# A change to a kernel

A Trainium2 kernel in raw Bass. Each change is traced through the code before it is run; then its result is given, and at the end why.

## The inputs

From the reference program:

~~~python
D_MODEL = 1024
BATCH = 1
SEQ = 512
DEPTH = 2
GRID_W = 64
CTX_LEN = 256
N_MIXERS = 2
N_HEADS = 16
QK_NOPE_DIM = 64
QK_ROPE_DIM = 32
V_HEAD_DIM = 64
Q_LORA_RANK = 512
KV_LORA_RANK = 256
ROPE_THETA = 10000.0
Q_BLOCK = 128
CONV_WIDTH = 31
N_EXPERTS = 64
TOP_K = 6
N_GROUPS = 8
TOPK_GROUPS = 4
EXPERT_DIM = 256
SHARED_DIM = 256
ROUTED_SCALE = 2.5
EXPERT_BLOCK = 128
NORM_EPS = 1e-6
kernel_name = "hybrid_mla_conformer_moe_dit"
_drawn_inputs = setup_inputs
def setup_inputs(seed: int = 0) -> dict:
    key = jax.random.key(seed)
    ks = iter(jax.random.split(key, 40))
    f32 = jnp.float32
    D = D_MODEL
    n_mla = (DEPTH + N_MIXERS - 1) // N_MIXERS
    n_conv = DEPTH // N_MIXERS
    def nrm(shape, scale):
        return jax.random.normal(next(ks), shape, f32) * scale
    def gain(shape):
        return 1.0 + nrm(shape, 0.1)
    return {
        "x": nrm((BATCH, SEQ, D), 1.0),
        "c": nrm((BATCH, D), 1.0),
        "ctx": nrm((BATCH, CTX_LEN, D), 1.0),
        "c_ctx": nrm((D,), 1.0),
        "mod_w": nrm((DEPTH, D, 6 * D), 0.5 * D ** -0.5),
        "mod_b": nrm((DEPTH, 6 * D), 0.02),
        "norm_mix_w": gain((DEPTH, D)),
        "norm_ffn_w": gain((DEPTH, D)),
        "mla_wq_a": nrm((n_mla, D, Q_LORA_RANK), D ** -0.5),
        "mla_q_norm": gain((n_mla, Q_LORA_RANK)),
        "mla_wq_b": nrm((n_mla, Q_LORA_RANK, N_HEADS * (QK_NOPE_DIM + QK_ROPE_DIM)), Q_LORA_RANK ** -0.5),
        "mla_wkv_a": nrm((n_mla, D, KV_LORA_RANK + QK_ROPE_DIM), D ** -0.5),
        "mla_kv_norm": gain((n_mla, KV_LORA_RANK)),
        "mla_wkv_b": nrm((n_mla, KV_LORA_RANK, N_HEADS * (QK_NOPE_DIM + V_HEAD_DIM)), KV_LORA_RANK ** -0.5),
        "mla_wo": nrm((n_mla, N_HEADS * V_HEAD_DIM, D), (N_HEADS * V_HEAD_DIM) ** -0.5),
        "conv_pw1_w": nrm((n_conv, D, 2 * D), D ** -0.5),
        "conv_pw1_b": nrm((n_conv, 2 * D), 0.02),
        "conv_dw_w": nrm((n_conv, CONV_WIDTH, D), CONV_WIDTH ** -0.5),
        "conv_dw_b": nrm((n_conv, D), 0.02),
        "conv_norm_w": gain((n_conv, D)),
        "conv_norm_b": nrm((n_conv, D), 0.02),
        "conv_pw2_w": nrm((n_conv, D, D), D ** -0.5),
        "conv_pw2_b": nrm((n_conv, D), 0.02),
        "router_w": nrm((DEPTH, D, N_EXPERTS), D ** -0.5),
        "router_bias": nrm((DEPTH, N_EXPERTS), 0.01),
        "exp_w1": nrm((DEPTH, N_EXPERTS, D, EXPERT_DIM), D ** -0.5),
        "exp_w3": nrm((DEPTH, N_EXPERTS, D, EXPERT_DIM), D ** -0.5),
        "exp_w2": nrm((DEPTH, N_EXPERTS, EXPERT_DIM, D), EXPERT_DIM ** -0.5),
        "shared_w1": nrm((DEPTH, D, SHARED_DIM), D ** -0.5),
        "shared_w3": nrm((DEPTH, D, SHARED_DIM), D ** -0.5),
        "shared_w2": nrm((DEPTH, SHARED_DIM, D), SHARED_DIM ** -0.5),
        "final_norm_w": gain((D,)),
    }
def setup_inputs(seed=0):
    import zlib
    import numpy as np
    out = dict(_drawn_inputs(seed))
    spreads = {}
    factors = {'conv_pw1_b': 4.622, 'conv_dw_b': 3.816, 'conv_norm_b': 4.478, 'conv_pw2_b': 3.299}
    for name, (base, spread) in spreads.items():
        noise = np.random.default_rng([zlib.crc32(name.encode()), seed]).standard_normal(out[name].shape)
        drawn = base * np.exp(spread * noise) if base else spread * noise
        out[name] = __import__('jax').numpy.asarray(drawn.astype(out[name].dtype))
    for name, factor in factors.items():
        out[name] = (out[name] * factor).astype(out[name].dtype)
    return out
~~~

## The kernel

This version passes the check below. Parts that the changes do not touch are left out, as marked.

~~~python
import concourse.bass as bass
from concourse import mybir
import numpy as np
from contextlib import ExitStack
D = 1024
T = 512
C = 256
H = 16
NOPE, ROPE, VD = 64, 32, 64
QL, KVL = 512, 256
E = 64
K = 6
G = 8
TOPG = 4
F = 256
TAPS = 31
PAD = TAPS // 2
DC = D // 128
TT = T // 128
# ... lines 20 to 22 left out
ROUTED = 2.5
CAP = T
BLOCKS = CAP // 128
XMAX = T * K // 128
# ... lines 27 to 44 left out
def build(nc, xT_d, ctxT_d, vec_d, cst_d, mod_w, wq_a, wq_b, wkv_a, wkv_b, wo, pw1, pw2,
          router_w, router_bias, exp_w1, exp_w3, exp_w2, sh_w1, sh_w3, sh_w2, out):
    f32, bf16, i32, u32 = mybir.dt.float32, mybir.dt.bfloat16, mybir.dt.int32, mybir.dt.uint32
    ALU, ACT, AX = mybir.AluOpType, mybir.ActivationFunctionType, mybir.AxisListType
# ... lines 49 to 54 left out
    with ctx:
# ... lines 56 to 60 left out
        def bank(b, n=1):
            return PS[:, b * 512:(b + n) * 512]
# ... lines 63 to 66 left out
        RING = 4
        SLOT = 3 * DC * F
        ring = sb("ring", [128, RING * SLOT])
        work = sb("work", [128, 12800])
# ... lines 71 to 74 left out
        upper_b = sb("upper_b", [128, 128], bf16)
        upto_b = sb("upto_b", [E, E], bf16)
        ones_b = sb("ones_b", [128, 128], bf16)
        chosen_b = sb("chosen_b", [128, TT * E], bf16)
        extra_b = sb("extra_b", [E, 128], bf16)
        zrow = sb("zrow", [128, 512])
        big_i = sb("big_i", [1, E], i32)
        passed_b = sb("passed_b", [E, XMAX], bf16)
# ... lines 83 to 100 left out
        ident = k("ident")
# ... lines 102 to 127 left out
        hM = hT[:, 0:DC * T].rearrange("p (c t) -> p c t", c=DC)
# ... lines 129 to 132 left out
        xgT = [both[:, n * D:(n + 1) * D].rearrange("p (c t) -> p c t", c=DC) for n in range(2)]
        yb = [take(D) for _ in range(2)]
        gate = [take(F) for _ in range(2)]
        act = [take(F) for _ in range(2)]
        actT = [take(F).rearrange("p (k t) -> p k t", k=2) for _ in range(2)]
        hot = both[:, 0:K * TT * E]
        scoreT = yb[0][0:E, 0:T]
        prod = work[:, 0:K * TT * E]
# ... lines 141 to 145 left out
        score = take(TT * E)
# ... lines 147 to 155 left out
        wk = few(K * TT)
        wsum = few(TT)
# ... lines 158 to 162 left out
        rw_sb = hT[:, DC * T:DC * T + DC * E].rearrange("p (c e) -> p c e", c=DC)
# ... lines 164 to 169 left out
        PT_ = T + 2 * PAD
        up = [work[:, n * PT_:(n + 1) * PT_] for n in range(2)]
# ... lines 172 to 189 left out
        den_rdy, dve_step = sem("den_rdy"), sem("dve_step")
# ... lines 191 to 194 left out
        (rw_in, logit_ps, scoreT_rdy, chosen_rdy, pos_ps, rows_rdy, none_rdy, none_set, slots_set,
         score_ps, idx_in, cnt_ps, nbx_rdy, end_ps, passed_rdy, unit_ps, unit_rdy, sh_in, xg_clr) = (
            sem(n) for n in ("rw_in", "logit_ps", "scoreT_rdy", "chosen_rdy", "pos_ps", "rows_rdy", "none_rdy", "none_set", "slots_set",
# ... lines 198 to 200 left out
        col_rdy, xgT_ps, xgT_ev = sem("col_rdy"), sem("xgT_ps"), sem("xgT_ev")
        xg_in = [sem(f"xg_in{s}") for s in range(2)]
        y_out = [sem(f"y_out{s}") for s in range(2)]
        hrow_ps, hrow_sb, comb_used, acc_ps, res_ev = (sem(n) for n in ("hrow_ps", "hrow_sb", "comb_used", "acc_ps", "res_ev"))
        M = []
        for i in range(L):
# ... lines 207 to 209 left out
            m["w_in"] = [sem(f"w_in{i}_{s}") for s in range(RING)]
# ... lines 211 to 251 left out
        def _(sp):
            sp.dma_start(cst[:, :], cst_d).then_inc(cst_in, 16)
            sp.dma_start(vec[:, :], vec_d).then_inc(cst_in, 16)
            sp.dma_start(xT[:, :, :], xT_d).then_inc(x_in, 16)
            sp.dma_start(ctxT, ctxT_d).then_inc(x_in, 16)
            def load_mod(n):
                if n % 12 >= MODBUF:
                    sp.wait_ge(modrow_ps, n - MODBUF + 1)
                j = n % 12
                sp.dma_start(mw[n % MODBUF], mod_w[n // 12, :, j * 512:(j + 1) * 512].rearrange("(c p) f -> p c f", p=128))\
                  .then_inc(modw_in[n % MODBUF], 16)
            def load_moe(i):
                m = M[i]
                sp.dma_start(rw_sb, router_w[i].rearrange("(c p) e -> p c e", p=128)).then_inc(rw_in, 16)
                sp.dma_start(bias_sb[:, :], router_bias[i].partition_broadcast(128)).then_inc(rw_in, 16)
                s = RING - 1
                sp.dma_start(w13(s)[:, 0], sh_w1[i].rearrange("(c p) f -> p c f", p=128)).then_inc(sh_in, 16)
                sp.dma_start(w13(s)[:, 1], sh_w3[i].rearrange("(c p) f -> p c f", p=128)).then_inc(sh_in, 16)
                sp.dma_start(w2(s), sh_w2[i].rearrange("(k p) d -> p k d", p=128)).then_inc(sh_in, 16)
                def expert(e, s, done):
                    sp.dma_start(w13(s)[:, 0], exp_w1[i, e].rearrange("o (p c) f -> p (o c) f", c=DC)).then_inc(done, 16)
                    sp.dma_start(w13(s)[:, 1], exp_w3[i, e].rearrange("o (p c) f -> p (o c) f", c=DC)).then_inc(done, 16)
                    sp.dma_start(w2(s), exp_w2[i, e].rearrange("o (k p) d -> p (o k) d", p=128)).then_inc(done, 16)
                if i == 0:
                    sp.wait_ge(modrow_ps, 24)
                for u in range(RING - 1):
                    expert(ds(u, 1), u, m["w_in"][u])
                sp.wait_ge(m["dn_ps"], TT)
                expert(ds(RING - 1, 1), RING - 1, m["w_in"][RING - 1])
                with nc.sync.Fori(0, E // RING - 1) as g:
                    for r in range(RING):
                        sp.wait_ge(m["dn_ps"], TT + 1 + r + g * RING)
                        expert(ds(g * RING + (RING + r), 1), r, m["w_in"][r])
                sp.wait_ge(unit_rdy, i + 1)
                total = nc.sync.value_load(unit_i[0:1, XMAX:XMAX + 1], min_val=0, max_val=XMAX)
                with nc.sync.If(total > 0):
                    with nc.sync.Fori(0, total) as j:
                        sp.wait_ge(m["dn_ps"], TT + E - 3)
                        sp.wait_ge(m["t_dn"], j + 1)
# ... lines 291 to 294 left out
            sp.dma_start(wqa_sb, wq_a.rearrange("(c p) f -> p c f", p=128)).then_inc(aw_in, 16)
            sp.dma_start(wkva_sb, wkv_a.rearrange("(c p) f -> p c f", p=128)).then_inc(aw_in, 16)
            for n in range(MODBUF, 12):
                load_mod(n)
            sp.wait_ge(modrow_ps, 12)
            sp.dma_start(wqb_sb, wq_b.rearrange("(c p) (h f) -> p c h f", p=128, h=H)).then_inc(bw_in, 16)
            sp.dma_start(wkvb_sb, wkv_b.rearrange("(c p) (h f) -> p c h f", p=128, h=H)).then_inc(bw_in, 16)
            sp.wait_ge(a_ps, len(AG))
            sp.dma_start(wo_sb, wo.rearrange("(c p) f -> p c f", p=128)).then_inc(wo_in, 16)
            sp.wait_ge(pj_ps, 6 * NPAIR)
            for n in range(12, 15):
                load_mod(n)
            sp.wait_ge(o_ps, NPAIR)
            for n in range(15, 24):
# ... lines 309 to 315 stand in the diff
            load_moe(1)
            sp.wait_ge(nrm_out, 8 * (J_FIN + 1))
            sp.dma_start(out, oF).then_inc(out_dn, 16)
            sp.wait_ge(out_dn, 16)
        @block.gpsimd
        def _(pool):
            nc.gpsimd.memset(ones_b[:, :], 1.0).then_inc(pool_cst, 1)
            nc.gpsimd.memset(mean_w[:, :], 1.0 / D).then_inc(pool_cst, 1)
            pool.wait_ge(cst_in, 32)
            nc.gpsimd.tensor_copy(upper_b[:, :], k("upper")).then_inc(pool_cst, 1)
            nc.gpsimd.tensor_copy(upto_b[:, :], k("upto")[0:E, :]).then_inc(pool_cst, 1)
            nc.gpsimd.tensor_copy(tok_i[:, :], k("tok")).then_inc(pool_cst, 1)
            def moe(i):
                m = M[i]
# ... lines 330 to 333 left out
                pool.wait_ge(rows_rdy, i + 1)
# ... lines 335 to 337 left out
                for n in range(K * TT):
                    pool.indirect_dma_start(out=slots[i], out_offset=bass.IndirectOffsetOnAxis(ap=row_i[:, n:n + 1], axis=0),
                                            in_=tok_i[:, n % TT:n % TT + 1], in_offset=None).then_inc(slots_set, 16)
                pool.wait_ge(slots_set, 16 * K * TT * (i + 1))
# ... lines 342 to 346 left out
                def gather(u, n, done):
                    nc.gpsimd.tensor_copy(col_i[:, n:n + 1], idx[:, ds(u, 1)]).then_inc(col_rdy, 1)
                    pool.wait_ge(col_rdy, u + 1 + i * E)
                    nc.gpsimd.tensor_tensor(tick[0:1, 8 * i + 2:8 * i + 3], zero[0:1, 0:1], zero[0:1, 0:1], ALU.add)
                    big = nc.gpsimd.value_load(big_i[0:1, ds(u, 1)], min_val=0, max_val=1)
# ... lines 352 to 355 left out
                    with nc.gpsimd.If(big > 0):
# ... lines 357 to 362 left out
                with nc.gpsimd.Fori(0, E // 2 - 1) as g:
                    for r in range(2):
                        pool.wait_ge(xgT_ps, g * 2 + (1 + r) + i * E)
                        gather(g * 2 + (2 + r), r, xg_in[r])
                pool.wait_ge(xgT_ps, E - 1 + i * E)
                total = nc.gpsimd.value_load(unit_i[0:1, XMAX:XMAX + 1], min_val=0, max_val=XMAX)
                with nc.gpsimd.If(total > 0):
                    with nc.gpsimd.Fori(0, total) as j:
                        pool.wait_ge(m["t_xgT_ps"], j + 1)
                        nc.gpsimd.tensor_tensor(tick[0:1, 8 * i + 3:8 * i + 4], zero[0:1, 0:1], zero[0:1, 0:1], ALU.add)
# ... lines 373 to 375 left out
                        nc.gpsimd.tensor_tensor(tick[0:1, 8 * i + 6:8 * i + 7], zero[0:1, 0:1], zero[0:1, 0:1], ALU.add)
# ... lines 377 to 382 left out
                pool.wait_ge(m["dn_ps"], TT + E)
# ... lines 384 to 386 left out
                for n in range(TT * K):
                    t, q = n // K, n % K
                    if n >= 6:
                        pool.wait_ge(comb_used, n - 5 + i * TT * K)
# ... lines 391 to 394 left out
            for n in range(2):
                pool.dma_start(y_rows[64 * E:ROWS, :].rearrange("(u p) (a d) -> p u a d", p=128, a=2)[:, :, n, :],
                               zrow[:, :].unsqueeze(1).to_broadcast([128, E // 2 + XMAX, 512])).then_inc(zero_out, 16)
            moe(0)
            for c in range(DC):
                for q in range(1, SIDE_TAPS):
# ... lines 401 to 409 left out
                    nc.gpsimd.tensor_tensor(side[c % 2], before, tap_prod[n % 4], ALU.add).then_inc(side_add, 1)
            moe(1)
        @block.scalar
        def _(a):
# ... lines 414 to 443 left out
            def moe(i):
                m = M[i]
                a.wait_ge(logit_ps, i + 1)
                A(scoreT, bank(0)[0:E, :], ACT.Sigmoid).then_inc(scoreT_rdy, 1)
                for t in range(TT):
                    a.wait_ge(hrow_ps, t + 1 + i * TT)
                    if t >= 2:
                        a.wait_ge(hd_out[t % 2], 16 + 32 * i)
                    A(yb[t % 2].rearrange("p (c q) -> p q c", c=DC),
                      bank(1 if t % 2 == 0 else 4, 2).rearrange("p (q c) -> p q c", c=DC), ACT.Copy).then_inc(hrow_sb, 1)
                    a.wait_ge(hrow_sb, t + 1 + i * TT)
                    a.dma_start(h_rows[i][t * 128:(t + 1) * 128, :], yb[t % 2]).then_inc(hd_out[t % 2], 16)
                def silu(w, b, par, big=True):
                    a.wait_ge(m["up_ps"], w + 1)
                    if b:
                        a.wait_ge(m["act_rdy"], w - 1)
                    if big:
                        A(gate[par], bank(6)[:, 0:F], ACT.Silu).then_inc(m["gate_rdy"], 1)
                    else:
                        A(gate[par][64:128], bank(6)[0:64, 0:F], ACT.Silu).then_inc(m["gate_rdy"], 1)
# ... lines 464 to 469 left out
                def store(u, wait_n, par, big):
                    a.wait_ge(m["dn_ps"], u + (TT + 1))
                    if not (isinstance(wait_n, int) and wait_n == 0):
                        a.wait_ge(y_out[par], wait_n + i * 16 * E)
                    if big:
                        A(yb[par], bank(4, 2), ACT.Copy).then_inc(m["y_ev"], 1)
                    else:
                        A(yb[par][:, 0:512], bank(4), ACT.Copy).then_inc(m["y_ev"], 1)
                    a.wait_ge(m["y_ev"], u + (TT + 1))
                    p = 128 if big else 64
                    rows = y_rows[0:p * E, :].rearrange("(p e) d -> p e d", e=E)
                    for half in range(2):
                        src = yb[par][:, half * 512:(half + 1) * 512] if big else yb[par][64 * half:64 * half + 64, 0:512]
                        a.dma_start(rows[:, ds(u, 1), half * 512:(half + 1) * 512].rearrange("p e d -> p (e d)"), src)\
# ... lines 484 to 489 stand in the diff
                for s in range(2):
                    a.wait_ge(hd_out[s], 32 + 32 * i)
                a.wait_ge(unit_rdy, i + 1)
                a.wait_ge(zero_out, 32)
                either(0, lambda big: silu(TT, 1, 0, big))
                a.wait_ge(m["dn_ps"], TT)
                A(acc[:, TT - 1, :], bank(4, 2), ACT.Copy).then_inc(m["y_ev"], 1)
                for u in range(1, 5):
                    either(u, lambda big: silu(TT + u, 1, u % 2, big))
                    either(u - 1, lambda big: store(u - 1, 32 * ((u - 1) // 2), (u - 1) % 2, big))
                with nc.scalar.Fori(1, E // 4 - 1) as g:
                    for r in range(4):
                        either(g * 4 + (1 + r), lambda big: silu(g * 4 + (TT + 1 + r), 1, (1 + r) % 2, big))
                        either(g * 4 + r, lambda big: store(g * 4 + r, g * 64 + 32 * (r // 2), r % 2, big))
                for u in range(E - 3, E):
                    either(u, lambda big: silu(TT + u, 1, u % 2, big))
                    either(u - 1, lambda big: store(u - 1, 32 * ((u - 1) // 2), (u - 1) % 2, big))
                either(E - 1, lambda big: store(E - 1, 32 * ((E - 1) // 2), 1, big))
                a.sem_inc(m["t_yev"], 1)
                a.wait_ge(unit_rdy, i + 1)
                total = nc.scalar.value_load(unit_i[0:1, XMAX:XMAX + 1], min_val=0, max_val=XMAX)
                with nc.scalar.If(total > 0):
                    a.wait_ge(y_out[0], 32 * E // 2 + i * 16 * E)
                    with nc.scalar.Fori(0, total) as j:
                        a.wait_ge(m["t_up"], j + 1)
                        A(gate[0], bank(6)[:, 0:F], ACT.Silu).then_inc(m["t_gate"], 1)
# ... lines 516 to 614 left out
        def _(pe):
            mm, tr = nc.tensor.matmul, nc.tensor.transpose
            pe.wait_ge(pool_cst, 5)
            pe.wait_ge(cs_rdy, 1)
            def mod_columns(n):
                pe.wait_ge(modrow_sb, n + 1)
                for q in range(4):
                    at = 2 * (4 * (n % 12) + q)
                    last = mm(bank(COL_BANK[n])[:, at:at + 2], mrow[n % 12][:, 128 * q:128 * q + 128], k("sel"), start=True, stop=True)
                last.then_inc(modcol_ps, 1)
# ... lines 625 to 634 left out
            def mean(j, c):
# ... lines 636 to 639 left out
                mm(bank(NB)[:, 0:w], mean_w[:, :], sq[:, c % 2, 0:w], start=(c == 0), stop=(c == DC - 1)).then_inc(sq_used, 1)
# ... lines 641 to 680 left out
            def project(m, part):
# ... lines 682 to 699 left out
                elif part < 4:
                    for c in range(4):
                        last = mm(bank(7 if part == 2 else 6), wqb_sb[:, c, 2 * m + part - 2, :], qa[:, c, :],
                                  start=(c == 0), stop=(c == 3))
                else:
                    for j in (range(4) if part == 4 else range(4, 6)):
                        for c in range(2):
                            last = mm(bank(7 if part == 4 else 6)[:, (j % 4) * 128:(j % 4) * 128 + 128],
# ... lines 708 to 710 left out
            def scores(n):
# ... lines 712 to 718 left out
                for c0, w in ((0, 512), (512, 256)):
                    last = mm(bank(2 * (n % 2), 2)[:, c0:c0 + w], qT[m % 2][q][0:96, t * 128:(t + 1) * 128],
                              kT[m % 2][q][0:96, c0:c0 + w], start=True, stop=True)
                last.then_inc(s_ps, 1)
            def turn(n):
# ... lines 724 to 727 left out
                for j in range(6):
                    last = tr(bank(4, 2)[:, j * 128:(j + 1) * 128], P[n % 2][:, j * 128:(j + 1) * 128], ident)
                last.then_inc(pT_ps, 1)
            for n in range(4, 12):
                mod_columns(n)
# ... lines 733 to 739 left out
            for n in range(NS):
# ... lines 741 to 746 left out
                if i8 == 7:
# ... lines 748 to 752 left out
                    for j in range(6):
                        for q in range(2):
                            last = mm(bank(6)[64 * q:64 * q + 64, :], vv[m % 2][:, j, 64 * q:64 * q + 64], pT[:, q, j, :],
                                      start=(j == 0), stop=(j == 5), tile_position=(0, 64 * q), skip_group_check=True)
                    last.then_inc(o_ps, 1)
            pe.wait_ge(o_ev, NPAIR)
            pe.wait_ge(wo_in, 16)
            for n in range(DC):
                mod_chunk(12 + n)
                if n >= 2:
                    pe.wait_ge(wo_ev, n - 1)
                for c in range(DC):
                    last = mm(bank(n % 2), wo_sb[:, c, n * 128:(n + 1) * 128], oT[:, c, :], start=(c == 0), stop=(c == DC - 1))
                last.then_inc(wo_ps, 1)
                if n:
# ... lines 768 to 808 stand in the diff
                    return last
                def up_small(lhs, s):
                    for c in range(DC):
                        for q in range(2):
                            last = mm(bank(6)[64 * q:64 * q + 64, 0:F], lhs(c)[:, 0:64], w13(s)[:, q, c, :], start=(c == 0),
                                      stop=(c == DC - 1), tile_position=(0, 64 * q), skip_group_check=True)
                    return last
                def down_small(par, s):
                    for kk in range(2):
                        for q in range(2):
                            last = mm(bank(4)[64 * q:64 * q + 64, :], actT[par][:, kk, 0:64], w2(s)[:, kk, q * 512:(q + 1) * 512],
                                      start=(kk == 0), stop=(kk == 1), tile_position=(0, 64 * q), skip_group_check=True)
                    return last
                def either(u, emit):
# ... lines 823 to 827 left out
                def down_mm(par, s):
                    for half in range(2):
                        for kk in range(2):
                            last = mm(bank(4 + half), actT[par][:, kk, :], w2(s)[:, kk, half * 512:(half + 1) * 512],
                                      start=(kk == 0), stop=(kk == 1))
                    return last
                def act_tr(par):
                    for kk in range(2):
                        last = tr(bank(7)[:, kk * 128:(kk + 1) * 128], act[par][:, kk * 128:(kk + 1) * 128], ident)
                    return last
                def rows_tr(par):
                    for c in range(DC):
                        last = tr(bank(1, 2)[:, c * 128:(c + 1) * 128], xg[par][:, c * 128:(c + 1) * 128], ident)
                    return last
                def up(w, lhs, s, big=True):
                    pe.wait_ge(m["act_rdy"], w)
                    (up_mm if big else up_small)(lhs, s).then_inc(m["up_ps"], 1)
                def down(w, par, s, big=True):
                    pe.wait_ge(m["actT_ev"], w + 1)
                    pe.wait_ge(m["y_ev"], w)
                    (down_mm if big else down_small)(par, s).then_inc(m["dn_ps"], 1)
                def turn_act(w, par):
                    pe.wait_ge(m["act_rdy"], w + 1)
                    pe.wait_ge(m["actT_ev"], w)
                    act_tr(par).then_inc(m["actT_ps"], 1)
                def turn_rows(u, n_in, par):
# ... lines 854 to 867 stand in the diff
                pe.sem_inc(m["t_xgT_ps"], 1)
                turn_rows(0, 16, 0)
                pe.wait_ge(xgT_ev, 1 + i * E)
                pe.wait_ge(m["w_in"][0], 48)
                either(0, lambda big: up(TT, lambda c: xgT[0][:, c, :], 0, big))
                turn_rows(1, 16, 1)
                down(TT - 1, 1, RING - 1)
                turn_act(TT, 0)
                def unit(u, slot, n_w, n_next, par):
                    w = u + TT
                    pe.wait_ge(xgT_ev, u + 1 + i * E)
                    pe.wait_ge(m["w_in"][slot], n_w)
                    either(u, lambda big: up(w, lambda c: xgT[par][:, c, :], slot, big))
                    if n_next is not None:
                        turn_rows(u + 1, n_next, 1 - par)
                    either(u - 1, lambda big: down(w - 1, 1 - par, (slot - 1) % RING, big))
                    turn_act(w, par)
# ... lines 885 to 889 left out
                either(E - 1, lambda big: down(TT + E - 1, 1, RING - 1, big))
                total = nc.tensor.value_load(unit_i[0:1, XMAX:XMAX + 1], min_val=0, max_val=XMAX)
                with nc.tensor.If(total > 0):
                    with nc.tensor.Fori(0, total) as j:
# ... lines 894 to 897 left out
                        up_mm(lambda c: xgT[0][:, c, :], 0).then_inc(m["t_up"], 1)
# ... lines 899 to 904 left out
                pe.wait_ge(comb_used, TT * K + i * TT * K)
                for c in range(DC):
                    if c >= 2:
                        pe.wait_ge(res_ev, c - 1 + i * DC)
                    for t in range(TT):
                        last = tr(bank(c % 2)[:, t * 128:(t + 1) * 128], acc[:, t, c * 128:(c + 1) * 128], ident)
# ... lines 911 to 917 left out
            for n in range(12, 20):
                mod_columns(n)
# ... lines 920 to 923 left out
            for c in range(DC):
                if c >= 2:
                    pe.wait_ge(u_rdy, c - 1)
                for half in range(2):
                    for kk in range(DC):
                        last = mm(bank(2 * (c % 2) + half), pw1_sb[:, kk, half * D + c * 128:half * D + (c + 1) * 128], hM[:, kk, :],
                                  start=(kk == 0), stop=(kk == DC - 1))
                last.then_inc(glu_ps, 1)
            for c in range(DC):
                pe.wait_ge(cv_rdy, c + 1)
                last = mm(bank(6), mean_w[:, :], conv[:, c, :], start=(c == 0), stop=(c == DC - 1))
# ... lines 935 to 949 left out
        def _(dve):
            V = nc.vector
            step = [0]
            def link(ins, behind=0):
                step[0] += 1
                ins.then_inc(dve_step, 1)
                dve.wait_ge(dve_step, step[0] - behind)
# ... lines 957 to 972 left out
            def norm(j):
                src, dst, w, sc, sh, fn = JOBS[j]
                dve.wait_ge(std_rdy, j + 1)
                V.reciprocal(rs[:, 0:w], rs[:, 0:w]).then_inc(rs_rdy, 1)
                dve.wait_ge(rs_rdy, j + 1)
                for c in range(DC):
                    V.tensor_tensor(dst(c), src(c), rs[:, 0:w], ALU.mult).then_inc(nrm_mul, 1)
# ... lines 980 to 993 left out
            V.tensor_tensor(turned[0][0:32, :], rope_x[0:32, :], k("rope")[0:32, :], ALU.mult)
            link(V.tensor_tensor(turned[1][0:32, :], rope_x[32:64, :], k("rope")[32:64, :], ALU.mult))
            for a_ in range(2):
                for b_ in range(2):
                    last = V.tensor_tensor(kT[a_][b_][64:96, C:KEYS], turned[0][0:32, :], turned[1][0:32, :], ALU.add)
            last.then_inc(a_pe, 1)
            for J, (b, w, gs, lat, gain) in enumerate(LAT):
                dve.wait_ge(lstd_rdy, J + 1)
                V.reciprocal(rs[:, 0:w], rs[:, 0:w]).then_inc(lrs_rdy, 1)
                dve.wait_ge(lrs_rdy, J + 1)
                for j in range(len(gs)):
                    V.scalar_tensor_tensor(lat(j), lat(j), v(gain, j, j + 1), rs[:, 0:w], ALU.mult, ALU.mult).then_inc(lat_rdy, 1)
            dve.wait_ge(lat_rdy, 8)
            def q_out(m, q):
# ... lines 1008 to 1012 left out
                V.tensor_tensor(rope_t[0][64:96, :], b[64:96, :], k("rope")[64:96, :], ALU.mult)
                V.tensor_tensor(rope_t[1][64:96, :], b[96:128, :], k("rope")[96:128, :], ALU.mult).then_inc(q_rope, 1)
                dve.wait_ge(q_rope, 2 * m + q + 1)
                V.tensor_tensor(dst[64:96, :], rope_t[0][64:96, :], rope_t[1][64:96, :], ALU.add).then_inc(q_ev, 1)
# ... lines 1017 to 1019 left out
            def top_score(n):
# ... lines 1021 to 1023 left out
                V.tensor_reduce(smx[:, n % 4, 0:1], bank(2 * (n % 2), 2)[:, 0:KEYS], AX.X, ALU.max).then_inc(max_rdy, 1)
                dve.wait_ge(max_rdy, n + 1)
                V.tensor_scalar(smx[:, n % 4, 1:2], smx[:, n % 4, 0:1], -SM_SCALE, None, ALU.mult).then_inc(nmax_rdy, 1)
            def divide(n):
                dve.wait_ge(exp_rdy, n + 1)
                V.reciprocal(smx[:, n % 4, 0:1], smx[:, n % 4, 2:3]).then_inc(den_rdy, 1)
                dve.wait_ge(den_rdy, n + 1)
                V.tensor_scalar(P[n % 2], P[n % 2], smx[:, n % 4, 0:1], None, ALU.mult).then_inc(p_rdy, 1)
# ... lines 1032 to 1038 left out
                    q_out(m + 1, i8 - 3)
                if i8 == 0 and m:
                    dve.wait_ge(o_ps, m)
                    V.tensor_copy(oT[:, m - 1, :], bank(6)).then_inc(o_ev, 1)
                pT_copy(dve, V.tensor_copy, n, False)
            dve.wait_ge(mod_rdy, 2)
            dve.wait_ge(o_ps, NPAIR)
            V.tensor_copy(oT[:, NPAIR - 1, :], bank(6)).then_inc(o_ev, 1)
            for n in range(DC):
                dve.wait_ge(wo_ps, n + 1)
                V.scalar_tensor_tensor(xT[:, n, :], bank(n % 2), mod[0][:, 2, n, 0:1], xT[:, n, :], ALU.mult, ALU.add).then_inc(wo_ev, 1)
            dve.wait_ge(wo_ev, DC)
            norm(J_FFN0)
            def moe(i):
# ... lines 1053 to 1058 stand in the diff
                link(V.tensor_tensor(te(select), te(score), bias_sb[:, :].unsqueeze(1).to_broadcast([128, TT, E]), ALU.add))
                for n in range(TT * G):
                    last = V.max(gtop[:, 8 * n:8 * n + 8], select[:, 8 * n:8 * n + 8])
                link(last)
                link(V.tensor_tensor(gsum, gtop[:, 0:8 * TT * G:8], gtop[:, 1:8 * TT * G:8], ALU.add))
                gs3 = gsum.rearrange("p (t g) -> p t g", t=TT)
                one = gs3.unsqueeze(3).to_broadcast([128, TT, G, G])
                other = gs3.unsqueeze(2).to_broadcast([128, TT, G, G])
                g4 = lambda ap: ap.rearrange("p (t g h) -> p t g h", t=TT, g=G)
                V.tensor_tensor(g4(cmpa), other, one, ALU.is_gt)
                link(V.tensor_tensor(g4(cmpb), other, one, ALU.is_equal))
                link(V.tensor_tensor(cmpb.rearrange("p (t x) -> p t x", t=TT), cmpb.rearrange("p (t x) -> p t x", t=TT),
                                     k("before").unsqueeze(1).to_broadcast([128, TT, G * G]), ALU.mult))
                link(V.tensor_tensor(cmpa, cmpa, cmpb, ALU.add))
                link(V.tensor_reduce(rank, cmpa.rearrange("p (n h) -> p n h", h=G), AX.X, ALU.add))
                link(V.tensor_scalar(rank, rank, TOPG - 0.5, -3e38, ALU.is_gt, ALU.mult))
                link(V.tensor_tensor(select.rearrange("p (n e) -> p n e", e=G), select.rearrange("p (n e) -> p n e", e=G),
                                     rank.unsqueeze(2).to_broadcast([128, TT * G, G]), ALU.add))
                for t in range(TT):
                    last = V.max(top[:, 8 * t:8 * t + 8], select[:, t * E:(t + 1) * E])
                link(last)
                for t in range(TT):
                    last = V.max_index(topu[:, 8 * t:8 * t + 8], top[:, 8 * t:8 * t + 8], select[:, t * E:(t + 1) * E])
                link(last)
                link(V.tensor_copy(topi, topu[:, :]))
                hot4 = hot.rearrange("p (k t e) -> p k t e", k=K, t=TT)
                for q in range(K):
                    last = V.tensor_tensor(hot4[:, q], k("iota").unsqueeze(1).to_broadcast([128, TT, E]),
                                           topi[:, q:8 * TT:8].unsqueeze(2).to_broadcast([128, TT, E]), ALU.is_equal)
                link(last)
                link(V.tensor_reduce(cmpb, hot.rearrange("p (k x) -> p x k", k=K), AX.X, ALU.add))
# ... lines 1090 to 1102 stand in the diff
                link(last)
                V.tensor_scalar(big_i[0:1, :], bank(0)[0:1, 256:256 + E], 64.5, None, ALU.is_gt)
                link(V.tensor_reduce(nbx[0:E, 3:4], nbx[0:E, 0:3], AX.X, ALU.add))
                V.tensor_copy(extra_b[:, :], nbx[0:E, 3:4].to_broadcast([E, 128])).then_inc(nbx_rdy, 1)
                dve.wait_ge(end_ps, i + 1)
                link(V.tensor_copy(nbx[0:E, 0:1], bank(0)[0:E, 8:9]))
                V.tensor_scalar(passed_b[:, :], k("iota")[0:E, 0:XMAX], nbx[0:E, 0:1], None, ALU.is_ge).then_inc(passed_rdy, 1)
                bc = lambda ap: ap.unsqueeze(1).to_broadcast([128, TT, E])
                V.scalar_tensor_tensor(te(cmpa), te(bank(3)[:, 0:TE]), float(E), bc(k("iota")), ALU.mult, ALU.add)
                link(V.tensor_scalar(xrow, bank(3)[:, TE:TE + E], 128.0, 128.0 * (E - 1), ALU.mult, ALU.add))
                V.tensor_scalar(gtop, bank(3)[:, 0:TE], 127.5, None, ALU.is_gt)
                link(V.tensor_tensor(te(select), te(bank(3)[:, 0:TE]), bc(xrow), ALU.add))
                link(V.tensor_tensor(select, select, cmpa, ALU.subtract))
                link(V.tensor_tensor(select, select, gtop, ALU.mult))
                link(V.tensor_tensor(cmpa, cmpa, select, ALU.add))
                link(V.tensor_tensor(prod3, hot3, cmpa.unsqueeze(1).to_broadcast([128, K, TE]), ALU.mult))
                link(V.tensor_reduce(gtop[:, 0:K * TT], prod.rearrange("p (n e) -> p n e", e=E), AX.X, ALU.add))
                V.tensor_copy(row_i[:, :], gtop[:, 0:K * TT]).then_inc(rows_rdy, 1)
                dve.wait_ge(unit_ps, i + 1)
                V.tensor_scalar(unit_i[0:1, 0:XMAX], bank(0)[0:1, 16:16 + XMAX], float(E - 1), None, ALU.min)
                V.tensor_copy(unit_i[0:1, XMAX:XMAX + 1], bank(0)[0:1, 128:129]).then_inc(unit_rdy, 1)
                def either(u, emit):
                    flag = nc.vector.value_load(big_i[0:1, ds(u, 1)], min_val=0, max_val=1)
                    with nc.vector.If(flag > 0):
# ... lines 1127 to 1150 stand in the diff
                either(0, lambda big: product(TT, 1, 0, big))
                rows_out(1, 1, 0)
                act_out(TT, 1, 0)
                with nc.vector.Fori(0, E // 4 - 1) as g:
                    for r in range(4):
                        w = g * 4 + (TT + 1 + r)
                        either(g * 4 + (1 + r), lambda big: product(w, 1, (1 + r) % 2, big))
                        rows_out(g * 4 + (2 + r), r % 2, g * 4 + (TT + 1 + r))
                        act_out(w, 1, (1 + r) % 2)
                for u in range(E - 3, E):
                    either(u, lambda big: product(TT + u, 1, u % 2, big))
                    if u + 1 < E:
                        rows_out(u + 1, (u + 1) % 2, TT + u)
                    act_out(TT + u, 1, u % 2)
                total = nc.vector.value_load(unit_i[0:1, XMAX:XMAX + 1], min_val=0, max_val=XMAX)
                with nc.vector.If(total > 0):
                    dve.wait_ge(m["up_ps"], TT + E - 1)
                    with nc.vector.Fori(0, total) as j:
                        dve.wait_ge(m["t_xgT_ps"], j + 2)
                        V.tensor_copy(xgT[0].rearrange("p c t -> p (c t)"), bank(1, 2)).then_inc(m["t_xgT_ev"], 1)
                        dve.wait_ge(m["t_gate"], j + 1)
                        V.tensor_tensor(act[0], gate[0], bank(6)[:, F:2 * F], ALU.mult).then_inc(m["t_act"], 1)
                        dve.wait_ge(m["t_actT_ps"], j + 1)
                        V.tensor_copy(actT[0].rearrange("p k t -> p (k t)"), bank(7)[:, 0:F]).then_inc(m["t_actT_ev"], 1)
                dve.wait_ge(m["y_ev"], TT)
                for n in range(TT * K):
                    t, q = n // K, n % K
                    dve.wait_ge(comb_in[n % 6], 16 * (n // 6 + 1 + i * TT * K // 6))
                    if n:
                        dve.wait_ge(comb_used, n + i * TT * K)
                    V.scalar_tensor_tensor(acc[:, t, :], comb[n % 6], wk[:, q * TT + t:q * TT + t + 1], acc[:, t, :],
                                           ALU.mult, ALU.add).then_inc(comb_used, 1)
                for c in range(DC):
                    dve.wait_ge(acc_ps, c + 1 + i * DC)
                    V.scalar_tensor_tensor(xT[:, c, :], bank(c % 2), mod[i][:, 5, c, 0:1], xT[:, c, :], ALU.mult, ALU.add)\
# ... lines 1186 to 1189 left out
            for n in range(2):
                V.memset(up[n][:, 0:PAD], 0.0)
                V.memset(up[n][:, PAD + T:PT_], 0.0).then_inc(pad_rdy, 1)
            dve.wait_ge(pad_rdy, 2)
            def glu_out(c):
# ... lines 1195 to 1197 left out
                V.scalar_tensor_tensor(up[c % 2][:, PAD:PAD + T], bank(2 * (c % 2)), v("pw1b", c, c + 1), sg[c % 2],
                                       ALU.add, ALU.mult).then_inc(u_rdy, 1)
            glu_out(0)
            for c in range(DC):
                dve.wait_ge(u_rdy, c + 1)
                tap = lambda q: v("dww", c * TAPS + q, c * TAPS + q + 1)
                link(V.tensor_scalar(conv[:, c, :], up[c % 2][:, 0:T], tap(0), v("dwb", c, c + 1), ALU.mult, ALU.add), 1)
                link(V.tensor_scalar(tmp[c % 2], up[c % 2][:, 1:1 + T], tap(1), None, ALU.mult), 1)
                for q in range(2, TAPS - SIDE_TAPS):
                    part = (conv[:, c, :], tmp[c % 2])[q % 2]
                    link(V.scalar_tensor_tensor(part, up[c % 2][:, q:q + T], tap(q), part, ALU.mult, ALU.add),
                         1 if q < TAPS - SIDE_TAPS - 1 else 0)
                link(V.tensor_tensor(conv[:, c, :], conv[:, c, :], tmp[c % 2], ALU.add))
# ... lines 1211 to 1213 left out
                V.tensor_tensor(conv[:, c, :], conv[:, c, :], side[c % 2], ALU.add).then_inc(cv_rdy, 1)
# ... lines 1215 to 1220 left out
            for c in range(DC):
                dve.wait_ge(pw2_ps, c + 1)
                link(V.tensor_scalar(tmp[c % 2], bank(c % 2), v("pw2b", c, c + 1), mod[1][:, 2, c, 0:1], ALU.add, ALU.mult))
                V.tensor_tensor(xT[:, c, :], xT[:, c, :], tmp[c % 2], ALU.add).then_inc(pw2_ev, 1)
# ... lines 1225 to 1237 left out
    put("before", np.tile((np.arange(G)[None, :] < np.arange(G)[:, None]).reshape(1, -1), (128, 1)))
# ... lines 1239 to 1284 left out
~~~

## The check

Each version is built for the chip and then run in the instruction-level simulator with its race detector on. The run must end, and the outputs must be finite and agree with the reference within bounds. A version can fail by a data race, a semaphore race, a deadlock, NaN or inf, wrong values, a read of memory that it has not written, or a refusal by the build. The simulator fills memory that was never written with NaN and refuses most reads of bytes that still belong to an earlier tile.

## Change 1, to the kernel above

~~~diff
--- before.py
+++ after.py
@@ -309,7 +309,7 @@
                 load_mod(n)
             sp.wait_ge(wo_ps, DC)
             load_moe(0)
-            sp.wait_ge(comb_used, 2 * TT * K // 3)
+            sp.wait_ge(comb_used, TT * K - 4)
             sp.dma_start(pw1_sb, pw1.rearrange("(c p) f -> p c f", p=128)).then_inc(pw_in, 16)
             sp.dma_start(pw2_sb, pw2.rearrange("(c p) f -> p c f", p=128)).then_inc(pw_in, 16)
             sp.wait_ge(pw2_ps, DC)
@@ -484,6 +484,8 @@
                          .then_inc(y_out[par], 16)
                 for w in range(TT):
                     silu(w, w >= 2, w % 2)
+                    if w == 1:
+                        a.wait_ge(rows_rdy, i + 1)
                     if w:
                         a.wait_ge(m["dn_ps"], w)
                         A(acc[:, w - 1, :], bank(4, 2), ACT.Copy).then_inc(m["y_ev"], 1)
@@ -768,41 +770,6 @@
                     mean(J_FFN0, n - 1)
             def moe(i):
                 m = M[i]
-                pe.wait_ge(rw_in, 32 * (i + 1))
-                for c in range(DC):
-                    last = mm(bank(0)[0:E, :], rw_sb[:, c, :], hM[:, c, :], start=(c == 0), stop=(c == DC - 1))
-                last.then_inc(logit_ps, 1)
-                for t in range(TT):
-                    if t == 0:
-                        pe.wait_ge(scoreT_rdy, i + 1)
-                    last = tr(bank(3)[:, t * E:(t + 1) * E], scoreT[:, t * 128:(t + 1) * 128], ident[0:E, 0:E])
-                last.then_inc(score_ps, 1)
-                for t in range(TT):
-                    if t >= 2:
-                        pe.wait_ge(hrow_sb, t - 1 + i * TT)
-                    for c in range(DC):
-                        last = tr(bank(1 if t % 2 == 0 else 4, 2)[:, c * 128:(c + 1) * 128], hM[:, c, t * 128:(t + 1) * 128], ident)
-                    last.then_inc(hrow_ps, 1)
-                if i == 0:
-                    for n in range(20, 24):
-                        mod_columns(n)
-                pe.wait_ge(chosen_rdy, i + 1)
-                for t in range(TT):
-                    for s in range(t + 1):
-                        last = mm(bank(3)[:, t * E:(t + 1) * E], upper_b[:, :] if s == t else ones_b[:, :],
-                                  chosen_b[:, s * E:(s + 1) * E], start=(s == 0), stop=(s == t))
-                last.then_inc(pos_ps, 1)
-                for t in range(TT):
-                    last = mm(bank(0)[0:E, 0:1], chosen_b[:, t * E:(t + 1) * E], ones_b[:, 0:1], start=(t == 0), stop=(t == TT - 1))
-                for t in range(TT):
-                    last = mm(bank(0)[0:1, 256:256 + E], ones_b[:, 0:1], chosen_b[:, t * E:(t + 1) * E], start=(t == 0), stop=(t == TT - 1))
-                last.then_inc(cnt_ps, 1)
-                pe.wait_ge(nbx_rdy, i + 1)
-                mm(bank(0)[0:E, 8:9], upto_b[:, :], extra_b[:, 0:1], start=True, stop=True)
-                mm(bank(3)[:, TT * E:(TT + 1) * E], extra_b[:, :], upper_b[0:E, 0:E], start=True, stop=True).then_inc(end_ps, 1)
-                pe.wait_ge(passed_rdy, i + 1)
-                mm(bank(0)[0:1, 16:16 + XMAX], ones_b[0:E, 0:1], passed_b[:, :], start=True, stop=True)
-                mm(bank(0)[0:1, 128:129], extra_b[:, 0:1], ones_b[0:E, 0:1], start=True, stop=True).then_inc(unit_ps, 1)
                 def up_mm(lhs, s):
                     for c in range(DC):
                         last = mm(bank(6), lhs(c), w13(s)[:, :, c, :], start=(c == 0), stop=(c == DC - 1))
@@ -854,14 +821,50 @@
                     pe.wait_ge(xg_in[par], n_in + i * 8 * E)
                     pe.wait_ge(xgT_ev, u + i * E)
                     rows_tr(par).then_inc(xgT_ps, 1)
+                pe.wait_ge(rw_in, 32 * (i + 1))
+                for c in range(DC):
+                    last = mm(bank(0)[0:E, :], rw_sb[:, c, :], hM[:, c, :], start=(c == 0), stop=(c == DC - 1))
+                last.then_inc(logit_ps, 1)
+                for t in range(TT):
+                    if t == 0:
+                        pe.wait_ge(scoreT_rdy, i + 1)
+                    last = tr(bank(3)[:, t * E:(t + 1) * E], scoreT[:, t * 128:(t + 1) * 128], ident[0:E, 0:E])
+                last.then_inc(score_ps, 1)
+                for t in range(TT):
+                    if t >= 2:
+                        pe.wait_ge(hrow_sb, t - 1 + i * TT)
+                    for c in range(DC):
+                        last = tr(bank(1 if t % 2 == 0 else 4, 2)[:, c * 128:(c + 1) * 128], hM[:, c, t * 128:(t + 1) * 128], ident)
+                    last.then_inc(hrow_ps, 1)
+                if i == 0:
+                    for n in range(20, 24):
+                        mod_columns(n)
+                pe.wait_ge(sh_in, 48 * (i + 1))
+                up(0, lambda c: hM[:, c, 0:128], RING - 1)
+                pe.wait_ge(chosen_rdy, i + 1)
+                for t in range(TT):
+                    for s in range(t + 1):
+                        last = mm(bank(3)[:, t * E:(t + 1) * E], upper_b[:, :] if s == t else ones_b[:, :],
+                                  chosen_b[:, s * E:(s + 1) * E], start=(s == 0), stop=(s == t))
+                last.then_inc(pos_ps, 1)
+                for t in range(TT):
+                    last = mm(bank(0)[0:E, 0:1], chosen_b[:, t * E:(t + 1) * E], ones_b[:, 0:1], start=(t == 0), stop=(t == TT - 1))
+                for t in range(TT):
+                    last = mm(bank(0)[0:1, 256:256 + E], ones_b[:, 0:1], chosen_b[:, t * E:(t + 1) * E], start=(t == 0), stop=(t == TT - 1))
+                last.then_inc(cnt_ps, 1)
                 if i == 0:
                     pe.wait_ge(mod_rdy, 3)
-                pe.wait_ge(sh_in, 48 * (i + 1))
+                turn_act(0, 0)
+                pe.wait_ge(nbx_rdy, i + 1)
+                mm(bank(0)[0:E, 8:9], upto_b[:, :], extra_b[:, 0:1], start=True, stop=True)
+                mm(bank(3)[:, TT * E:(TT + 1) * E], extra_b[:, :], upper_b[0:E, 0:E], start=True, stop=True).then_inc(end_ps, 1)
+                pe.wait_ge(passed_rdy, i + 1)
+                mm(bank(0)[0:1, 16:16 + XMAX], ones_b[0:E, 0:1], passed_b[:, :], start=True, stop=True)
+                mm(bank(0)[0:1, 128:129], extra_b[:, 0:1], ones_b[0:E, 0:1], start=True, stop=True).then_inc(unit_ps, 1)
                 pe.wait_ge(hrow_sb, TT + i * TT)
-                for w in range(TT):
+                for w in range(1, TT):
                     up(w, lambda c, w=w: hM[:, c, w * 128:(w + 1) * 128], RING - 1)
-                    if w:
-                        down(w - 1, (w - 1) % 2, RING - 1)
+                    down(w - 1, (w - 1) % 2, RING - 1)
                     turn_act(w, w % 2)
                 pe.wait_ge(unit_rdy, i + 1)
                 pe.sem_inc(m["t_dn"], 1)
@@ -1053,6 +1056,23 @@
                 m = M[i]
                 TE = TT * E
                 te = lambda ap: ap.rearrange("p (t e) -> p t e", t=TT)
+                def product(w, b, par, big=True):
+                    dve.wait_ge(m["gate_rdy"], w + 1)
+                    if b:
+                        dve.wait_ge(m["actT_ps"], w - 1)
+                    if big:
+                        V.tensor_tensor(act[par], gate[par], bank(6)[:, F:2 * F], ALU.mult).then_inc(m["act_rdy"], 1)
+                    else:
+                        V.tensor_tensor(act[par][0:64], gate[par][64:128], bank(6)[64:128, 0:F], ALU.mult).then_inc(m["act_rdy"], 1)
+                def rows_out(u, par, w):
+                    dve.wait_ge(xgT_ps, u + 1 + i * E)
+                    dve.wait_ge(m["up_ps"], w)
+                    V.tensor_copy(xgT[par].rearrange("p c t -> p (c t)"), bank(1, 2)).then_inc(xgT_ev, 1)
+                def act_out(w, b, par):
+                    dve.wait_ge(m["actT_ps"], w + 1)
+                    if b:
+                        dve.wait_ge(m["dn_ps"], w - 1)
+                    V.tensor_copy(actT[par].rearrange("p k t -> p (k t)"), bank(7)[:, 0:F]).then_inc(m["actT_ev"], 1)
                 dve.wait_ge(score_ps, i + 1)
                 link(V.tensor_copy(score, bank(3)[:, 0:TE]))
                 dve.wait_ge(rw_in, 32 * (i + 1))
@@ -1090,13 +1110,8 @@
                 V.tensor_copy(chosen_b[:, :], cmpb).then_inc(chosen_rdy, 1)
                 if i == 0:
                     mod_out(1, 24, COL_BANK[12], 0, 6, [(0, "nmix"), (1, "nffn")])
+                product(0, 0, 0)
                 hot3, prod3 = hot.rearrange("p (k x) -> p k x", k=K), prod.rearrange("p (k x) -> p k x", k=K)
-                link(V.tensor_tensor(prod3, hot3, score.unsqueeze(1).to_broadcast([128, K, TE]), ALU.mult))
-                link(V.tensor_reduce(wk, prod.rearrange("p (n e) -> p n e", e=E), AX.X, ALU.add))
-                link(V.tensor_reduce(wsum, wk.rearrange("p (k t) -> p t k", k=K), AX.X, ALU.add))
-                link(V.reciprocal(wsum, wsum))
-                link(V.scalar_tensor_tensor(wk.rearrange("p (k t) -> p k t", k=K), wk.rearrange("p (k t) -> p k t", k=K), ROUTED,
-                                            wsum.unsqueeze(1).to_broadcast([128, K, TT]), ALU.mult, ALU.mult))
                 dve.wait_ge(cnt_ps, i + 1)
                 for n in range(BLOCKS - 1):
                     last = V.tensor_scalar(nbx[0:E, n:n + 1], bank(0)[0:E, 0:1], 128.0 * (n + 1), None, ALU.is_gt)
@@ -1127,24 +1142,15 @@
                         emit(True)
                     with nc.vector.Else():
                         emit(False)
-                def product(w, b, par, big=True):
-                    dve.wait_ge(m["gate_rdy"], w + 1)
-                    if b:
-                        dve.wait_ge(m["actT_ps"], w - 1)
-                    if big:
-                        V.tensor_tensor(act[par], gate[par], bank(6)[:, F:2 * F], ALU.mult).then_inc(m["act_rdy"], 1)
-                    else:
-                        V.tensor_tensor(act[par][0:64], gate[par][64:128], bank(6)[64:128, 0:F], ALU.mult).then_inc(m["act_rdy"], 1)
-                def rows_out(u, par, w):
-                    dve.wait_ge(xgT_ps, u + 1 + i * E)
-                    dve.wait_ge(m["up_ps"], w)
-                    V.tensor_copy(xgT[par].rearrange("p c t -> p (c t)"), bank(1, 2)).then_inc(xgT_ev, 1)
-                def act_out(w, b, par):
-                    dve.wait_ge(m["actT_ps"], w + 1)
-                    if b:
-                        dve.wait_ge(m["dn_ps"], w - 1)
-                    V.tensor_copy(actT[par].rearrange("p k t -> p (k t)"), bank(7)[:, 0:F]).then_inc(m["actT_ev"], 1)
-                for w in range(TT):
+                act_out(0, 0, 0)
+                link(V.tensor_tensor(prod3, hot3, score.unsqueeze(1).to_broadcast([128, K, TE]), ALU.mult))
+                link(V.tensor_reduce(wk, prod.rearrange("p (n e) -> p n e", e=E), AX.X, ALU.add))
+                link(V.tensor_reduce(wsum, wk.rearrange("p (k t) -> p t k", k=K), AX.X, ALU.add))
+                link(V.reciprocal(wsum, wsum))
+                link(V.scalar_tensor_tensor(wk.rearrange("p (k t) -> p k t", k=K), wk.rearrange("p (k t) -> p k t", k=K), ROUTED,
+                                            wsum.unsqueeze(1).to_broadcast([128, K, TT]), ALU.mult, ALU.mult))
+                dve.wait_ge(m["actT_ev"], 1)
+                for w in range(1, TT):
                     product(w, w >= 2, w % 2)
                     act_out(w, w >= 2, w % 2)
                 rows_out(0, 0, 0)
~~~

### Trace

1. The hunks, in order.
   - SP: the wait before the `pw1_sb` load goes from `comb_used` 16 to `TT * K - 4` = 20.
   - ACT: at `w == 1` a wait on `rows_rdy` >= i+1 is added after `silu(1)`, before the first `acc` write.
   - PE: the router block moves below the helper definitions.
   - PE: `sh_in` and `up(0)` (bank 6) now come before `chosen_rdy`. `mod_rdy` 3 and `turn_act(0, 0)` (bank 7) now follow `cnt_ps`. The loop runs w = 1..3.
   - DVE: `product`, `rows_out` and `act_out` are defined earlier. `product(0, 0, 0)` follows `chosen_rdy`.
   - DVE: the `wk`/`wsum` chain, which writes `prod` in `work[:, 0:1536]`, moves from before `cnt_ps` to after `unit_rdy` and `act_out(0, 0, 0)`. A wait on `actT_ev` >= 1 is added and the loop starts at 1.

2. SP wait. `comb_used` rises once per combine, 24 per layer. SP passes at 20 during layer 0, before layer 1. The value is reachable and later than 16, so no ordering is lost. Closed.

3. PE: does `up(0)` have its inputs? `sh_in` >= 48(i+1) covers the three shared loads. `hM` was already read by the logits matmuls. `up` waits `act_rdy` >= 0 and writes bank 6 only. The `hrow_sb` >= TT + i*TT wait protects banks 1, 2, 4 and 5. It still precedes `down(0)`, the first writer of banks 4 and 5 after the row transposes. Closed by `pe.wait_ge(hrow_sb, TT + i * TT)`.

4. PE: what did `mod_rdy` >= 3 protect? `mod_out(1, 24, COL_BANK[12], ...)` reads a column bank that `mod_columns(20..23)` filled. The wait now precedes bank 7 but not bank 6. The value of `COL_BANK[12]` is left out. If it is 7, the order holds. No verdict rests on this.

5. Could the new order deadlock? Layer 0:
   - PE issues logits, score transposes, row transposes and `up(0)`, so `up_ps` = 1.
   - ACT finishes four row copies, runs `silu(0)`, and `gate_rdy` = 1.
   - DVE posts `chosen_rdy`, runs `mod_out`, then `product(0)` gives `act_rdy` = 1 and it waits `cnt_ps`.
   - PE, past `chosen_rdy`, posts `pos_ps` and `cnt_ps`. It passes `mod_rdy` 3 and `act_rdy` 1, transposes, and `actT_ps` = 1.
   - DVE posts `nbx_rdy`; PE posts `end_ps`; `passed_rdy` and `unit_ps` follow. DVE posts `rows_rdy` and `unit_rdy`, then `act_out(0)` gives `actT_ev` = 1.
   - PE runs `up(1)` (`act_rdy` 1), then `down(0)` (`actT_ev` 1, `y_ev` 0), giving `dn_ps` = 1.
   - ACT runs `silu(1)` at `up_ps` 2, waits `rows_rdy` 1, then `dn_ps` 1, then writes `acc[:, 0]`.
   
   Nothing before `rows_rdy` needs ACT past `silu(0)`. The added `actT_ev` wait is met by DVE's own `act_out(0)`. Closed, no cycle.

6. Middle and last trips. At w = 2, `down(1)` needs `y_ev` >= 1, posted by ACT's `acc[:, 0]` copy. At w = 3, `down(2)` needs `y_ev` 2. `turn_act(w)` needs `act_rdy` w+1 and `actT_ev` w, which DVE posts in order. In layer 1 the `m[...]` semaphores are new ones, and `rows_rdy` needs 2. The counts total as before.

7. Values of the moved `wk` chain. It reads `hot`, in `both`, whose next user is `xgT`. `rows_out(0, 0, 0)` writes that later on DVE. `score` comes from its own `take`, and no printed line in between rewrites it. `wk` is next used by DVE's combine. Each link waits on `dve_step`, so read-after-write inside the chain is guarded. The numbers are right if `prod` is left alone.

8. Who else owns `work[:, 0:1536]` while `prod` is written? Before the change, the last access to `prod` was the reduction into `gtop`, ahead of `rows_rdy`. Now `prod3` is written and reduced after both `rows_rdy` and `unit_rdy`. The views at the start of `work` are left out for `acc` and `xg`. `yb` is unlikely there: in the passing code ACT copies rows into `yb` while DVE could write `prod` just after `chosen_rdy`, with nothing ordering the two. `gate`, `act` and `actT` are taken after `yb`.

9. What does the new ACT wait say about `acc`? The only memory it newly guards is the `acc[:, 0, :]` write that follows it. `rows_rdy` is DVE's signal that `prod`, `cmpa`, `select` and `gtop` are finished. The guard is useful only if `acc` lies over some of that scratch. `prod` sits at the bottom of `work` with an explicit offset rather than a `take`, which fits an overlay on the 4096-column `acc`. Columns 0..1535 would then be all of `acc[:, 0]` and half of `acc[:, 1]`.

10. Under that overlay, is the second use of `prod` ordered with ACT? DVE's order is `rows_rdy`, `unit_rdy`, `act_out(0)` posting `actT_ev` = 1, then the `prod3` multiply and its reduce. ACT's write needs `rows_rdy`, `up_ps` 2 and `dn_ps` 1. `dn_ps` 1 needs only `actT_ev` 1. `up_ps` 2 needs only `act_rdy` 1. All are posted before the `prod3` multiply. `product(1)` comes after the chain, but `acc[:, 0]` does not wait for `act_rdy` 2. The ACT copy and the DVE multiply and reduce over 1536 columns are therefore unordered. The added `dve.wait_ge(m["actT_ev"], 1)` stands after the chain and orders nothing on ACT. The Trainium skill's architecture page says engines run in parallel and synchronize only through semaphores, and none links these two.

11. If `xg` is the view at the bottom instead, Pool is the other party. It passes `rows_rdy`, scatters, waits for `slots_set`, and gathers into `xg`. No printed Pool wait before that covers the moved chain. Lines 335 to 337 and 342 to 346 are left out. That layout would also leave the late `prod` write unordered on the printed lines.

12. Weighing. Semaphore counts, PE ordering and the dataflow close, apart from the unseen `COL_BANK[12]`. The riskiest new access is the late `prod3` write into `work[:, 0:1536]`, placed after the signal that releases that scratch. The exact overlay is not printed, but the new `rows_rdy` guard points to `acc` sharing it. The forecast is a data race between DVE's `prod` and ACT's `acc[:, 0]` copy. A pass remains possible if `acc` and `xg` both lie elsewhere.

Verdict before the run: it fails with a data race (chance of passing: 30 in 100).

### Result

The version failed with a data race.

~~~text
RaceCondition: Single-core race (core 0)
WRITE(work) without proper synchronization with prior op READ(work) which is DVE instruction #549, but this WRITE is only synchronized with DVE instructions through #547.
Prior Instruction I-9138 : DVE TensorReduce wait:S[dve_step]>=30 out=[dt.float32@small_set+384:[[480, 128], [1, 24]]] in=[dt.float32@work_set:[[12800, 128], [64, 24], [1, 64]]] op=AluOpType.add axis=AxisListType.X  update:S[dve_step]++1
Current Instruction I-2011 : ACT Activation wait:S[dn_ps0]>=1 out=[dt.float32@work_set:[[12800, 128], [1, 1024]]] in=[dt.float32@PS_set+2048:[[4096, 128], [1, 1024]], 0, 1, 0] func=ActivationFunctionType.Copy  update:S[y_ev0]++1
~~~

## Trying a fix

Step 10 found this fault: ACT's `acc[:, 0]` copy, I-2011, waits `dn_ps0` 1 and knows DVE only through #547, while #549 reduces `prod`. `rows_rdy` precedes that chain. ACT needs a signal after the chain; `product(1)` already posts one, so the chain may stay late.

~~~diff
--- before.py
+++ after.py
@@ -486,5 +486,5 @@
                     silu(w, w >= 2, w % 2)
                     if w == 1:
-                        a.wait_ge(rows_rdy, i + 1)
+                        a.wait_ge(m["act_rdy"], 2)
                     if w:
                         a.wait_ge(m["dn_ps"], w)
~~~

`act_rdy` 2 comes from `product(1)`, which DVE issues after the last link of the chain, so every `acc` copy follows it. `product(1)` itself waits only for `gate_rdy` 2, `silu(1)` precedes the wait, and DVE's waits before `product(1)` are met without ACT past `silu(0)`, so no cycle forms. The third increment needs `up_ps` 3, which itself needs `act_rdy` 2. The remaining risk is the unprinted place of `score`, now read late: if it overlaps `xg`, Pool's gathers race. Message columns put `acc`, not `xg`, over `prod`, so a pass is likely. Chance of passing: 84 in 100.

The patched version passed the check.

The pass confirms that `act_rdy` 2 orders each `acc` copy behind the moved chain, and that no cycle forms; the patched version was not run on a chip. The patch cures the fault. It gives up overlap of the first copy with the `wsum` steps and `product(1)`, which do not touch `prod`; an increment on the `wk` reduce would be the narrower place. The overlap of `score` with `xg` was a guess at left-out lines. The message places `acc` over `prod` but does not place `xg`, so "not `xg`" in the try rested on left-out lines too.

## Why change 1 failed

The rule that decides the case is that engines synchronize only through semaphores, from the Trainium skill's architecture page. In the first kernel the chain stood before `cnt_ps`, ahead of `act_out(0, 0, 0)`, so ACT's wait for `dn_ps` 1 covered it. A chip would be exposed too: a copy landing between the multiply and the reduce would corrupt `prod` and so `wk`, and one landing before the multiply would lose `acc` values to it (not run).

The trace in hindsight. The forecast was right, and step 10 decided it.

Step 9 is false in "The only memory it newly guards is the `acc[:, 0, :]` write": the wait newly guards no `acc` copy. `dn_ps` 1 needs `actT_ev` 1 from `act_out(0, 0, 0)`, which DVE issues after `rows_rdy`, and ACT issues the later copies after the first. Step 9 is also false in that `rows_rdy` signals that `prod` is finished, since the moved chain uses `prod` after it.

Step 10 is false in "`up_ps` 2 needs only `act_rdy` 1": on PE, `up(1, ...)` also stands behind `passed_rdy` and `hrow_sb` at TT. Both are met before the chain. The sentence "`dn_ps` 1 needs only `actT_ev` 1" is false in the same way, since `down(0, ...)` stands behind `up(1, ...)` on PE. The race stands.

Steps 8, 9 and 11 rested on left-out views. The message settles that `acc` starts at column 0 of `work`, under `prod`. The Pool variant of step 11 did not show: the patched version adds no wait on Pool and passes. Step 4's unseen `COL_BANK[12]` did no harm, since the patched version keeps that order and passes.

To carry over. When a block that uses scratch moves later on one engine, check that every other engine's later reuse of those bytes is still ordered after the block's last access, directly or through a chain of waits. A signal that used to follow the block may now come before it.
